# A change to a kernel

A Trainium2 kernel in Tile. Each change is traced through the code before it is run; then its result is given, and at the end why.

## The inputs

From the reference program:

~~~python
D_MODEL = 1024
BATCH = 1
SEQ = 512
DEPTH = 1
GRID_W = 64
CTX_LEN = 256
EPS = 1e-6
MLA_HEADS = 8
MLA_NOPE = 64
MLA_ROPE = 32
MLA_V_HEAD = 64
MLA_Q_LORA = 384
MLA_KV_LORA = 256
MLA_WIDTH = MLA_HEADS * MLA_V_HEAD
MLA_SCALE = (MLA_NOPE + MLA_ROPE) ** -0.5
ROPE_AXIS_DIM = MLA_ROPE // 2
ROPE_THETA = 10000.0
Q_BLOCK = 128
GLA_HEADS = 4
GLA_HEAD_K = 128
GLA_HEAD_V = 128
GLA_KEY = GLA_HEADS * GLA_HEAD_K
GLA_VALUE = GLA_HEADS * GLA_HEAD_V
GLA_QSCALE = GLA_HEAD_K ** -0.5
GATE_RANK = 16
GATE_NORM = 16.0
GLA_CHUNK = 64
D_FF = 2816
CONV_W = 3
IN_SPLITS = (MLA_Q_LORA, MLA_KV_LORA, MLA_ROPE, GLA_KEY, GLA_KEY, GLA_VALUE, GLA_VALUE, 2 * GATE_RANK, 2 * D_MODEL)
IN_COLS = sum(IN_SPLITS)
kernel_name = "hybrid_mla_gla_convglu_dit"
_drawn_inputs = setup_inputs
def setup_inputs(seed: int = 0) -> dict:
    key = jax.random.key(seed)
    ks = jax.random.split(key, 24)
    f32 = jnp.float32
    def normal(k, shape, s=1.0):
        return s * jax.random.normal(k, shape, f32)
    def dense(k, shape, fan_in, gain=1.0):
        return normal(k, shape, gain * fan_in ** -0.5)
    def norm_gain(k, shape):
        return 1.0 + normal(k, shape, 0.05)
    return {
        "x": normal(ks[0], (BATCH, SEQ, D_MODEL)),
        "c": normal(ks[1], (BATCH, D_MODEL)),
        "ctx": normal(ks[2], (BATCH, CTX_LEN, D_MODEL)),
        "c_ctx": normal(ks[3], (D_MODEL,)),
        "w_ada": dense(ks[4], (DEPTH, D_MODEL, 6 * D_MODEL), D_MODEL, 0.5),
        "b_ada": normal(ks[5], (DEPTH, 6 * D_MODEL), 0.01),
        "norm1_g": norm_gain(ks[6], (DEPTH, D_MODEL)),
        "w_in": dense(ks[7], (DEPTH, D_MODEL, IN_COLS), D_MODEL),
        "q_norm_g": norm_gain(ks[8], (DEPTH, MLA_Q_LORA)),
        "w_uq": dense(ks[9], (DEPTH, MLA_Q_LORA, MLA_HEADS * (MLA_NOPE + MLA_ROPE)), MLA_Q_LORA),
        "kv_norm_g": norm_gain(ks[10], (DEPTH, MLA_KV_LORA)),
        "w_ukv": dense(ks[11], (DEPTH, MLA_KV_LORA, MLA_HEADS * (MLA_NOPE + MLA_V_HEAD)), MLA_KV_LORA),
        "gla_w_decay": dense(ks[12], (DEPTH, 2, GATE_RANK, GLA_KEY), GATE_RANK),
        "gla_b_decay": normal(ks[13], (DEPTH, 2, GLA_KEY), 0.1),
        "gla_norm_g": norm_gain(ks[14], (DEPTH, GLA_HEAD_V)),
        "w_br_mla": dense(ks[15], (DEPTH, MLA_WIDTH, D_MODEL), MLA_WIDTH),
        "w_br_gla": dense(ks[16], (DEPTH, GLA_VALUE, D_MODEL), GLA_VALUE),
        "w_out": dense(ks[17], (DEPTH, D_MODEL, D_MODEL), D_MODEL),
        "norm2_g": norm_gain(ks[18], (DEPTH, D_MODEL)),
        "w_up": dense(ks[19], (DEPTH, D_MODEL, 2 * D_FF), D_MODEL),
        "conv_w": dense(ks[20], (DEPTH, CONV_W, CONV_W, D_FF), CONV_W * CONV_W),
        "conv_b": normal(ks[21], (DEPTH, D_FF), 0.01),
        "w_down": dense(ks[22], (DEPTH, D_FF, D_MODEL), D_FF),
        "final_g": norm_gain(ks[23], (D_MODEL,)),
    }
def setup_inputs(seed=0):
    import zlib
    import numpy as np
    out = dict(_drawn_inputs(seed))
    spreads = {}
    factors = {'ctx': 3.775,
     'c_ctx': 3.183,
     'b_ada': 5.415,
     'norm1_g': 4.866,
     'q_norm_g': 8.0,
     'w_uq': 4.111,
     'kv_norm_g': 8.0,
     'gla_w_decay': 3.211,
     'gla_b_decay': 8.0,
     'gla_norm_g': 8.0,
     'norm2_g': 3.533,
     'conv_b': 43.178}
    for name, (base, spread) in spreads.items():
        noise = np.random.default_rng([zlib.crc32(name.encode()), seed]).standard_normal(out[name].shape)
        drawn = base * np.exp(spread * noise) if base else spread * noise
        out[name] = jnp.asarray(drawn.astype(out[name].dtype))
    for name, factor in factors.items():
        out[name] = (out[name] * factor).astype(out[name].dtype)
    return out
~~~

## The kernel

This version passes the check below. Parts that the changes do not touch are left out, as marked.

~~~python
from contextlib import ExitStack
import numpy as np
import concourse.bass as bass
import concourse.tile as tile
from concourse import mybir
from concourse._compat import with_exitstack
F32 = mybir.dt.float32
F32R = mybir.dt.float32r
I32 = mybir.dt.int32
AF = mybir.ActivationFunctionType
ALU = mybir.AluOpType
AX = mybir.AxisListType
T = 512
# ... lines 14 to 16 left out
NH = 8
# ... lines 18 to 23 left out
ATT_SCALE = 96.0 ** -0.5
# ... lines 25 to 36 left out
def _constants():
    k = {}
    i = np.arange(128)
    ident = np.eye(128, dtype=np.float32)
    twice_diag = np.ones((128, 128), np.float32) + ident
    below = ((i[:, None] % 64) < i[None, :64]).astype(np.float32)
    sel = np.zeros((128, 4), np.float32)
    for n in range(4):
        sel[n::32, n] = 1.0
    t = np.arange(T)
    inv = (np.float32(10000.0) ** (-np.arange(0, 16, 2, dtype=np.float32) / np.float32(16))).astype(np.float32)
    ar = (t // 64).astype(np.float32)[:, None] * inv
# ... lines 49 to 58 stand in the diff
NCONST = 128 * 2 + 64 + 4
@with_exitstack
def block_kernel(ctx: ExitStack, tc: tile.TileContext, p, out):
    nc = tc.nc
    pinned, behind = set(), {}
    class Engine:
        def __init__(self, name, eng):
            self.name, self.eng = name, eng
        def __getattr__(self, op):
            fn = getattr(self.eng, op)
            def call(*args, **kw):
                if self.name in behind:
# ... lines 71 to 75 left out
    V, A, G, PE, SY = (Engine("V", nc.vector), Engine("A", nc.scalar), Engine("G", nc.gpsimd),
                       Engine("PE", nc.tensor), Engine("SY", nc.sync))
    cnt = [0]
    def tl(pool, shape, dt, tag, bufs=None):
        cnt[0] += 1
        kw = {} if bufs is None else {"bufs": bufs}
        return pool.tile(shape, dt, name=f"{tag}_{cnt[0]}", tag=tag, **kw)
    cpool = ctx.enter_context(tc.tile_pool(name="cpool", bufs=1))
    small = ctx.enter_context(tc.tile_pool(name="small", bufs=2))
    s4 = ctx.enter_context(tc.tile_pool(name="s4", bufs=30))
# ... lines 86 to 92 left out
    def S4(shape, dt=F32R):
        return tl(s4, shape, dt, "s4")
    def S4f():
        return S4([128, 1024], F32)
    def sm(n, tag, bufs=2):
        return tl(small, [128, n], F32, tag, bufs)
# ... lines 99 to 102 left out
    def f(ap):
        return ap.bitcast(F32)
    def tt(eng, out_, a, b, op):
        return eng.tensor_tensor(out=out_, in0=a, in1=b, op=op)
    def sub(eng, out_, a, b):
        eng.tensor_tensor(out=out_, in0=a, in1=b, op=ALU.subtract)
    def split(hi, lo, src, eng=None):
        A.copy(hi, src)
        sub(eng or G, lo, src, f(hi))
    def mm3(o, sh, sl, mh, ml, first, last):
        PE.matmul(o, lhsT=sh, rhs=mh, start=first, stop=False)
        PE.matmul(o, lhsT=sh, rhs=ml, start=False, stop=False)
        return PE.matmul(o, lhsT=sl, rhs=mh, start=False, stop=last)
# ... lines 116 to 119 left out
    def grp(ap, a):
        return ap.rearrange("p (a b) -> p a b", a=a)
# ... lines 122 to 125 left out
    def rstd(ss, n, inv_n):
        v, r, t = sm(n, f"rv{n}"), sm(n, f"rr{n}"), sm(n, f"rt{n}")
        V.tensor_scalar(out=v, in0=ss, scalar1=inv_n, scalar2=EPS, op0=ALU.mult, op1=ALU.add)
        V.tensor_scalar(out=r.bitcast(I32), in0=v.bitcast(I32), scalar1=-0.5, scalar2=1597463007.0,
                        op0=ALU.mult, op1=ALU.add)
        V.tensor_scalar(out=v, in0=v, scalar1=-0.5, scalar2=None, op0=ALU.mult)
        for _ in range(3):
# ... lines 133 to 140 left out
    def rstd_exp(ss, n, inv_n, v=None):
        r, t = sm(n, f"rr{n}"), sm(n, f"rt{n}")
        if v is None:
            v = sm(n, f"rv{n}")
            V.tensor_scalar(out=v, in0=ss, scalar1=-0.5 * inv_n, scalar2=-0.5 * EPS, op0=ALU.mult, op1=ALU.add)
        A.activation(r, v, AF.Ln, scale=-2.0)
        A.activation(r, r, AF.Exp, scale=-0.5)
# ... lines 148 to 161 left out
    def load_cols(w, c0, n=128, k0=0, k1=KT):
        r = raw_tile()
        load[0] = SY.dma_start(out=k3(r, k1 - k0, n), in_=w[:, k0:k1, c0:c0 + n])
        return r
    def split_w(r, n=1024, eng=None):
        h, l = whl()
        split(h[:, 0:n], l[:, 0:n], r[:, 0:n], eng)
        return h, l
    cst = tl(cpool, [128, NCONST], F32, "cst")
# ... lines 171 to 189 left out
    def mod_part(c0, acc, tile_):
        for k0 in (0, 4):
            r3 = k3(tile_(), 4, 256)
            SY.dma_start(out=r3, in_=w_ada[:, k0:k0 + 4, c0:c0 + 256])
            for k in range(4):
                c_ = csilu[:, k0 + k:k0 + k + 1]
                if k0 + k == 0:
                    V.tensor_scalar(out=acc, in0=r3[:, k, :], scalar1=c_, scalar2=None, op0=ALU.mult)
                else:
                    V.scalar_tensor_tensor(out=acc, in0=r3[:, k, :], scalar=c_, in1=acc, op0=ALU.mult, op1=ALU.add)
        return acc
    def mod_steps(c0, acc, tile_):
        r_ = [k3(tile_(), 4, 256) for _ in range(2)]
        for i in range(2):
            load[0] = SY.dma_start(out=r_[i], in_=w_ada[:, 4 * i:4 * i + 4, c0:c0 + 256])
# ... lines 205 to 225 left out
    def mp_tile():
        return sm(256, "mp", 2)
# ... lines 228 to 235 left out
    def mod_begin(tile_, acc=None):
        begun.append(mod_part(3072 + len(begun) * 256, mp_tile() if acc is None else acc, tile_))
# ... lines 238 to 241 left out
    hTh = [S4([128, 2, 512]) for _ in range(4)]
    hTl = [S4([128, 2, 512]) for _ in range(4)]
# ... lines 244 to 250 left out
    def proj(w, ps, tokens=lat, n=512):
        wh, wl = k3(w[0], 8, 128), k3(w[1], 8, 128)
        for k in range(KT):
            h_, l_ = tokens(k)
            last = mm3(ps[:, 0:n], wh[:, k, :], wl[:, k, :], h_, l_, k == 0, k == 7)
        return last
    LF = S4([128, 1024])
    lfs = LF[:, 0:768]
    wst = S4([128, 1024])
    oT = [None] * 4
    masks = S4f()
    cstat2, filler = masks[:, 0:512], masks[:, 512:1024]
    cstat = [grp(cstat2[:, 256 * i:256 * i + 256], KT) for i in range(2)]
    with tc.tile_pool(name="e1", bufs=1) as e1:
        def EK(n=768, dt=F32):
# ... lines 266 to 272 stand in the diff
        V.memset(cstat2, 0.0)
        V.memset(filler, 1.0)
        G.memset(f(wst), 0.0)
        def load_rows(eng, name, k):
            src = p[name]
            if name == "c_ctx":
                src = src.rearrange("(a b) -> a b", b=128)
            elif name == "gla_b_decay":
                src = src[0].rearrange("x (a b) -> (x a) b", b=128)
            else:
                src = src.rearrange("x (a b) -> (x a) b", b=128)
            r0 = ROW0[name]
            eng.dma_start(out=pk[r0:r0 + k, :] if r0 < NROW1 else pk2[r0 - NROW1:r0 - NROW1 + k, :], in_=src)
        ada, wraw, wj, xs, wq_raw, wkv_raw = {}, {}, {}, {}, [], []
        def load_ada(j):
            ada[j] = S4([128, 8, 128], F32), k3(raw_tile(), 8, 128)
            for i in range(2):
                SY.dma_start(out=ada[j][i], in_=w_ada[:, :, i * 1024 + j * 128:i * 1024 + j * 128 + 128])
        def load_w(j):
            wraw[j] = EK()
            SY.dma_start(out=wraw[j][:, 0:640], in_=w_in[:, j, CQ:CQ + 640])
        def load_x(t):
            xs[t] = S4([128, 1024], F32)
            src = p["x"][0, t * 128:(t + 1) * 128, :] if t < 4 else p["ctx"][0, (t - 4) * 128:(t - 3) * 128, :]
            SY.dma_start(out=xs[t], in_=src)
        def load_wq(k):
            wq_raw.append(EK())
            SY.dma_start(out=wq_raw[k], in_=w_uq[:, k, :])
        def load_wkv(k):
            wkv_raw.append(raw_tile())
            SY.dma_start(out=wkv_raw[k], in_=w_ukv[:, k, :])
        kvw = [[S4([128, 4, 256]) for _ in range(2)] for _ in range(2)]
        wpair = []
        def split_latents(j, parts=(0, 1)):
            r = wraw[j]
            if j % 2 == 0 and 0 in parts:
                wpair[:] = whl()
            wj[j] = [w[:, j % 2 * 384:j % 2 * 384 + 384] for w in wpair]
            both = (([kvw[j // 4][i][:, j % 4, :] for i in range(2)], r[:, 384:640]), (wj[j], r[:, 0:384]))
            for i in parts:
                (h_, l_), w = both[i]
                if len(parts) == 1 and i == 1:
                    V.tensor_copy(h_, w)
                    sub(G, l_, w, f(h_))
                else:
                    split(h_, l_, w)
        wqh, wql = [], []
# ... lines 320 to 331 stand in the diff
                wkv[s] = (S4([128, 1024]), S4([128, 1024])) if s else whl()
            r4 = wkv_raw[k].rearrange("p (h s d) -> p h s d", h=8, s=2)[:, :, s, :]
            hv, lv = [grp(w[:, k * 512:(k + 1) * 512], 8) for w in wkv[s]]
            A.copy(hv, r4)
            sub(G, lv, r4, f(hv))
        def load_misc():
            src = k3(raw_tile(), 8, 128)
            SY.dma_start(out=src[:, :, 0:32], in_=w_in[:, :, CKR:CKR + 32])
            for x in range(2):
                SY.dma_start(out=src[:, :, 64 + 32 * x:80 + 32 * x], in_=w_in[:, :, CLOW + 16 * x:CLOW + 16 * x + 16])
            return src
        def split_misc(src):
            mh, ml_ = S4([128, 8, 128]), S4([128, 8, 128])
            sw_i = src[:, :, 0:32].rearrange("p k (a s d) -> p k a s d", a=2, s=2)
            sw_o = src[:, :, 32:64].rearrange("p k (a s d) -> p k a s d", a=2, s=2)
            lo_o = src[:, :, 64:128].rearrange("p k (x u d) -> p k x u d", x=2, u=2)
# ... lines 348 to 350 left out
            split(mh, ml_, src, V)
            return mh, ml_
        mr = []
        def misc_copy():
            mr.append(S4f())
            for d in range(2):
                A.copy(mr[0][64 * d:64 * d + 32, 0:512], mps[0][64 + 32 * d:96 + 32 * d, :])
        def misc_parts():
            for d in range(2):
                rw = slice(64 * d, 64 * d + 32)
                G.tensor_copy(lfs[rw, 0:512], mr[0][rw, 0:512])
                sub(G, lfs[64 * d + 32:64 * d + 64, 0:512], mr[0][rw, 0:512], f(lfs[rw, 0:512]))
        def decay_weights():
            r, wd2 = S4f(), S4([128, 2, 512])
            for d in range(2):
                SY.dma_start(out=r[64 * d:64 * d + 16, 0:512], in_=p["gla_w_decay"][0, d])
            for d in range(2):
                yield
                rw = slice(64 * d, 64 * d + 16)
                G.tensor_copy(wd2[rw, 0, :], r[rw, 0:512])
                yield
                sub(G, wd2[rw, 1, :], r[rw, 0:512], f(wd2[rw, 0, :]))
                for n in range(3):
                    SY.dma_start(out=f(wst)[64 * d + 16 * n:64 * d + 16 * n + 16, 512 * d:512 * d + 512],
                                 in_=f(wd2)[rw, n % 2, :])
        junk = tl(e1, [128, 1024], mybir.dt.bfloat16, "ph", 2)
        def squared(t0):
            ss = sm(2, "ssx2")
            for t in range(2):
                A.activation(junk, xs[t0 + t], AF.Square, accum_out=ss[:, t:t + 1])
# ... lines 381 to 386 left out
        two, single = [p2(), p2()], [pb() for _ in range(4)]
        accK, accQ, accR, mp = *two, single[0], single[3]
# ... lines 389 to 408 left out
        def columns(j, ctx_, t0, n):
            tps[0] += not ctx_
            tp = (mp if j < 6 else single[2])[:, j % 2 * 256:j % 2 * 256 + 256] if ctx_ else single[1 + tps[0] % 2]
# ... lines 412 to 414 left out
        def modulated(j, ctx_, t0, n, tp):
            ht = EP()
            A.activation(ht[:, 0:128 * n], tp[:, 0:128 * n], AF.Identity, scale=scc[:, j, ctx_:ctx_ + 1],
                         bias=shc[:, j, ctx_:ctx_ + 1])
            h_, l_ = cxt(j) if ctx_ else lat(j, t0 * 128, n * 128)
            V.tensor_copy(h_, ht[:, 0:128 * n])
            sub(V, l_, ht[:, 0:128 * n], f(h_))
        def kv_w(j, k):
            return [kvw[j // 4][i][:, j % 4, k * 128:(k + 1) * 128] for i in range(2)]
        def kv_latents(j, a, b):
            h_, l_ = lat(j, a, b - a)
            for k in range(2):
                mm3(kb_[k][:, a:b], *kv_w(j, k), h_, l_, j == 0 and a == 0, j == 7)
        def q_latents(j, a, b, k0=0, k1=3):
            h_, l_ = lat(j, a, b - a)
            for k in range(k0, k1):
                ws = slice(k * 128, (k + 1) * 128)
                mm3(qb_[k][:, a:b], wj[j][0][:, ws], wj[j][1][:, ws], h_, l_, j == 0 and a == 0, j == 7)
        def fill(ps, n, width=256):
            for _ in range(n):
                mm(ps[:, 0:width], filler[:, 0:128], filler[:, 0:width])
        pinned |= {"PE", "V", "A", "G", "SY"}
        for name, k in ROWS[0:4]:
            load_rows(A, name, k)
        SY.dma_start(out=cst[:, 0:132], in_=p["consts"][:, 0:132])
# ... lines 440 to 449 left out
        ps_ = single[1]
# ... lines 451 to 454 left out
        se, sc_ = sm(16, "se", 1), sm(16, "sc_", 1)
        A.activation(se, cc, AF.Exp, scale=-1.0)
        V.tensor_scalar(out=se, in0=se, scalar1=1.0, scalar2=None, op0=ALU.add)
# ... lines 458 to 461 left out
        G.tensor_copy(cstat[1][:, :, 2:4], cstat[0][:, :, 0:2])
        ss = squared(0)
        PE.transpose(single[2][:, 0:NROW1], pk[0:NROW1, :], ident[0:NROW1, 0:NROW1])
        fill(accK, 1)
        V.tensor_copy(pcol[:, 16:NROW1], single[2][:, 16:NROW1])
# ... lines 467 to 502 left out
        def extra_loads(j):
            if j == 1:
                for name, k in ROWS[4:]:
                    load_rows(G, name, k)
                for (dst, a, b) in ((pw[:, 0, :], 0, 128), (pw[0:70, 1, :], 128, 198)):
                    G.dma_start(out=dst, in_=p["conv_w"][0].rearrange("a b (c d) -> (a b c) d", d=128)[a:b])
                load_ada(4)
                load_w(4)
            elif j == 2:
                load_ada(5)
                load_w(5)
                load_x(4)
                load_x(5)
                SY.dma_start(out=cst[:, 132:NCONST], in_=p["consts"][:, 132:NCONST])
            elif j == 3:
                load_ada(6)
                load_w(6)
                load_ada(7)
                load_w(7)
# ... lines 522 to 530 stand in the diff
                    load_wkv(k)
        def context(a, b):
            tp = [columns(kt, 1, 0, 2) for kt in range(a, b)]
            for kt in range(a, b):
                modulated(kt, 1, 0, 2, tp[kt - a])
        mraw_, ssc = [], sm(2, "ssx2")
        for j in range(1, 8):
            n = j + 1
            if n < 8:
                tp = columns(n, 0, 0, 4)
                rows = modulation(n)
            if j in (5, 6):
# ... lines 543 to 546 left out
            if j == 5:
                ps_ = single[2 - tps[0] % 2]
# ... lines 549 to 564 left out
            if j in (3, 4):
                A.activation(junk, xs[j + 1], AF.Square, accum_out=ssc[:, j - 3:j - 2])
            if j == 3:
                for _ in range(2):
                    cTh.append(S4([128, 4, 256]))
                    cTl.append(S4([128, 4, 256]))
# ... lines 571 to 574 left out
        pinned.discard("SY")
        def spread(ps, r_, n):
            for t in range(n):
                mm(ps[:, t * 128:(t + 1) * 128], r_[:, t:t + 1].broadcast_to([128, 128]), ident)
# ... lines 579 to 584 left out
        kvLh, kvLl, kvC = S4([128, 2, 512]), S4([128, 2, 512]), S4([128, 4, 256])
# ... lines 586 to 593 left out
        def misc(i, k0=0, k1=KT):
            tokens, n = ((lat, 512), (cxt, 256))[i]
            for k in range(k0, k1):
                h_, l_ = tokens(k)
                mm3(mps[i], mwh[:, k, :], mwl[:, k, :], h_, l_, k == 0, k == 7)
        def misc_out(i):
            n = (512, 256)[i]
            for d in range(2):
                src = mps[i][64 + 32 * d:96 + 32 * d, :]
                hi = lfs[64 * d:64 * d + 32, 512 * i:512 * i + n]
                A.copy(hi, src)
                sub(V, lfs[64 * d + 32:64 * d + 64, 512 * i:512 * i + n], src, f(hi))
        VV = [S4([128, 1024]) for _ in range(6)]
        kps, turn = [None], [1]
# ... lines 608 to 630 stand in the diff
            for (a, b, n) in ((0, 512, 0), (512, 768, 1)):
                for k in range(2):
                    ws = slice(k * 512 + pr * 128, k * 512 + (pr + 1) * 128)
                    mh, ml = kvl(k)[n]
                    mm3(kp[:, a:b], wkv[0][0][:, ws], wkv[0][1][:, ws], mh, ml, k == 0, k == 1)
        def key_parts(i):
            kp = kps[0][64 * i:64 * i + 64, 0:768]
            A.copy(kTh[i][0:64, :], kp)
            sub(V, kTl[i][0:64, :], kp, f(kTh[i][0:64, :]))
        def values(t, ps):
            for k in range(2):
                sh, sl = kvl(k, t)
                mm3(ps, sh, sl, *[w[:, k * 512:(k + 1) * 512] for w in wkv[1]], k == 0, k == 1)
        def values_out(t, ps):
            v4 = VV[t].rearrange("p (r b d) -> p r b d", r=4, b=4)
            p4 = ps.rearrange("p (r i d) -> p r i d", r=4, i=2)
            A.copy(v4[:, :, 0::3, :], p4)
            sub(V, v4[:, :, 1:3, :], p4, f(v4[:, :, 0::3, :]))
        q2s, P, open_, exped_ = {}, {h: [] for h in range(NH)}, [], []
        def scores(h, n):
            i, q2 = h % 2, q2s[h]
            cs = slice(n * 128, (n + 1) * 128)
            sp = wide()
            for (a, b) in ((0, 512), (512, 768)):
                mm3(sp[:, a:b], q2[:, 0, cs], q2[:, 1, cs], kTh[i][:, a:b], kTl[i][:, a:b], True, True)
            mx, rs = sm(1, "mx", 4), sm(1, "rs", 4)
# ... lines 657 to 670 stand in the diff
        def heads_out(h, po):
            i, pr = h % 2, h // 2
            if i == 0:
                oT[pr] = S4([128, 2, 512])
            rw, ro = slice(64 * i, 64 * i + 64), slice(64 - 64 * i, 128 - 64 * i)
            hi, lo = oT[pr][rw, 0, :], oT[pr][rw, 1, :]
            A.copy(hi, po[rw, :])
            sub(V, lo, po[rw, :], f(hi))
            tt(V, lo, po[ro, :], f(lo), ALU.add)
        def turned(h, s):
            half, kk = divmod(s, 3)
            tp = single[s % 2]
# ... lines 683 to 686 left out
            ph, pl = tl(e1, [128, 512], F32R, "ph", 2), tl(e1, [128, 512], F32R, "pl", 2)
            A.copy(ph, tp)
            sub(V, pl, tp, f(ph))
# ... lines 690 to 700 left out
        def gla_v_load(i):
            graw.append(S4f())
            SY.dma_start(out=k3(graw[i], 2, 512), in_=w_in[:, 2 * i:2 * i + 2, CGV:CGV + 512])
        def gla_v_split(k):
            if k % 2 == 0:
                whl_[:] = whl()
            wv.append([w[:, k % 2 * 512:k % 2 * 512 + 512] for w in whl_])
            split(*wv[k], graw[k // 2][:, k % 2 * 512:k % 2 * 512 + 512])
        whl_ = []
        def gla_v(t, k0=0, k1=KT):
            if k0 == 0:
                if t % 2 == 0:
                    glav.append(S4([128, 2, 512], F32))
                gps[t] = two[1 - t // 2][:, t % 2 * 512:t % 2 * 512 + 512] if t < 4 else pb()
            for k in range(k0, k1):
                sh, sl = tok(k, t)
                glv[0] = mm3(gps[t], sh, sl, *wv[k], k == 0, k == 7)
            if k1 == KT:
                A.copy(glav[t // 2][:, t % 2, :], gps[t])
        def between(h, s):
            n = ((0, 1, 2, None, 3, None), (None, 0, 1, 2, 3, None))[h % 2][s]
            even = h % 2 == 0
            if h + 2 < NH and even and s == 5:
                key_parts(1)
# ... lines 725 to 741 stand in the diff
            if h == 2:
                next(dw, None)
            if h == 4 and s > 1:
                gla_v_load(s - 2)
            for k in range(KT):
                if (h, s) == gla_steps[k]:
                    gla_v_split(k)
            if (h, s) == (1, 2):
                pinned.add("G")
                misc_parts()
                pinned.discard("G")
            if h == 0 and s < 2:
                values(4 + s, single[3])
                values_out(4 + s, single[3])
            if (h, s) == (6, 5):
                begun.append(mp_tile())
                m0.append(mod_steps(3072, begun[0], raw_tile))
                next(m0[0])
                behind["SY"] = load[0]
            if h == 7:
# ... lines 762 to 768 stand in the diff
        qA, qB, qC = S4([128, 2, 512]), S4([128, 2, 512]), S4([128, 2, 512])
        qch = [qA[:, 0, :], qA[:, 1, :], qC[:, 0, :]]
        qcl = [qB[:, 0, :], qB[:, 1, :], qC[:, 1, :]]
        sums = single[3]
        mps[0], mps[1] = single[2], sums[:, 0:256]
        vk = sm(4, "rv4")
        vq = sm(6, "rv6")
        def q_latent(k):
            g_ = col("q_norm_g", k)
            A.activation(qch[k], qb_[k], AF.Copy, scale=g_)
            V.scalar_tensor_tensor(out=qcl[k], in0=qb_[k], scalar=g_, in1=f(qch[k]), op0=ALU.mult, op1=ALU.subtract)
        def ctx_latents(a, b):
            for j in range(a, b):
                h_, l_ = cxt(j)
                mm3(cb_[0], *kv_w(j, 0), h_, l_, j == 0, False)
                mm3(cb_[1], *kv_w(j, 1), h_, l_, False, j == 7)
        sk, sq = [EK() for _ in range(2)], []
# ... lines 786 to 792 left out
        sq.append(EK())
        A.activation(sq[0][:, 0:512], qb_[0], AF.Square)
        rk = rstd_exp(None, 4, None, vk)
        spread(sums, rk, 4)
        split_wq(1)
        ctx_latents(4, 8)
        for k in (1, 2):
            sq.append(EK())
# ... lines 801 to 804 left out
        A.copy(rb[:, 0:512], sums)
        for k in range(2):
            V.scalar_tensor_tensor(out=kn[k][:, 0:512], in0=kb_[k], scalar=col("kv_norm_g", k), in1=rb[:, 0:512],
                                   op0=ALU.mult, op1=ALU.mult)
            if k == 0:
                sc = EK()
                A.activation(sc[:, 0:512], single[1], AF.Square)
            A.copy(kvLh[:, k, :], kn[k][:, 0:512])
        for k in range(2):
            sub(V, kvLl[:, k, :], kn[k][:, 0:512], f(kvLh[:, k, :]))
        misc(0, 0, 3)
        q_latent(1)
        q_latent(2)
        totals(sums, sq[0:1], 4)
        totals(sums[:, 4:], [sc, sc[:, 256:]], 2)
        misc(0, 3, 8)
        scaled(vq[:, 0:4], sums[:, 0:4], 384)
        scaled(vq[:, 4:6], sums[:, 4:6], 256)
# ... lines 823 to 833 stand in the diff
        for a in (0, 32):
            tt(V, rot2[32 - a:64 - a, 0:512], mps[0][a:a + 32, :], ksin[a:a + 32, :], ALU.mult)
        for k in range(2):
# ... lines 837 to 846 stand in the diff
        kTh, kTl = [EK(768, F32R), EK(768, F32R)], [EK(768, F32R), EK(768, F32R)]
        A.copy(kTh[0][64:128, :], rot[0:64, :])
# ... lines 849 to 863 stand in the diff
        normed(1)
        for w in (kTh, kTl):
            V.tensor_copy(w[1][64:128, :], f(w[0])[64:128, :])
        values_out(1, single[3])
        scores(0, 2)
        normed()
        values_out(2, single[1])
        exped()
        scores(0, 3)
        normed()
        values(3, single[2])
        step = turned(0, 0)
        exped()
        values_out(3, single[2])
        normed()
        pinned.discard("G")
        pend = None
        for h in range(NH):
            po = single[2 + h % 2]
            for s in range(6):
                next_ = turned(h + (s == 5), (s + 1) % 6) if (h, s) != (NH - 1, 5) else None
# ... lines 885 to 891 left out
    def sigmoid(dst, ps):
        A.activation(dst, ps, AF.Exp, scale=-1.0)
        A.activation(dst, dst, AF.Ln, bias=1.0)
        return A.activation(dst, dst, AF.Exp, scale=-1.0)
    yT = [None] * GH
    m1 = [None] * 4
    gt1 = S4([128, 1024], F32)
    G.dma_start(out=gt1, in_=p["b_ada"][0:1, 2048:3072].broadcast_to([128, 1024]))
    gate_ = ctx.enter_context(tc.tile_pool(name="gate", bufs=1))
    gt2 = tl(gate_, [128, 1024], F32, "gt2")
    G.memset(gt2, 0.0)
    SY.dma_start(out=gt2[0:1, :], in_=p["b_ada"][0:1, 5120:6144])
    def gate_part(j, pool):
        acc = gt2[:, j * 256:j * 256 + 256]
        for k0 in (0, 4):
            r3 = k3(tl(pool, [128, 1024], F32, "wa", 2), 4, 256)
            SY.dma_start(out=r3, in_=w_ada[:, k0:k0 + 4, 5120 + j * 256:5376 + j * 256])
            for k in range(4):
                V.scalar_tensor_tensor(out=acc, in0=r3[:, k, :], scalar=csilu[:, k0 + k:k0 + k + 1], in1=acc,
                                       op0=ALU.mult, op1=ALU.add)
    with tc.tile_pool(name="egl", bufs=1) as eg:
        smask = LF[:, 768:1024].bitcast(mybir.dt.bfloat16)
        pinned.add("G")
        G.memset(smask, 1.0)
        G.memset(grp(smask, 4)[:, :, 0:1], 0.0)
        pinned.discard("G")
# ... lines 918 to 923 left out
        def proj_kq(h):
# ... lines 925 to 929 left out
            A.copy(gk, kp[:, 0:768])
            wq = split_w(load_cols(w_in, CGQ + h * 128))
            qp = pb()
            key_end[0] = proj(wq, qp)
            gq = tl(eg, [128, 512], F32, "gq", 1)
            A.activation(gq, qp, AF.Copy, scale=GQ_SCALE)
            return gk, gq
        def decay(h):
# ... lines 938 to 945 left out
            for t1, t2, z in ((T1, T2, z2), (C1, C2, c2)):
                for d in range(2):
                    bd = col("gla_b_decay", 4 * d + h)
                    A.activation(t1[:, d, :], z[d], AF.Abs, bias=bd)
                    V.tensor_scalar(out=t2[:, d, :], in0=z[d], scalar1=bd, scalar2=0.0, op0=ALU.add, op1=ALU.min)
                A.activation(t1, t1, AF.Exp, scale=-1.0)
                A.activation(t1, t1, AF.Ln, bias=1.0)
                sub(V, t2, t2, t1)
# ... lines 954 to 958 left out
            for d, (mi, la, tot) in enumerate(((63, 127, 255), (64, 0, 0))):
                B4 = grp(T1[:, d, :], 4)
                V.tensor_copy(ml[:, 0, 4 * d:4 * d + 4], B4[:, :, mi])
                V.tensor_copy(ml[:, 1, 4 * d:4 * d + 4], B4[:, :, la])
                sub(V, grp(T2[:, d, :], 4), B4, B4[:, :, mi:mi + 1].broadcast_to([128, 4, 128]))
                V.tensor_scalar(out=C2[:, d, :], in0=C1[:, d, :], scalar1=C1[:, d, tot:tot + 1], scalar2=-1.0,
                                op0=ALU.subtract, op1=ALU.mult)
            sub(V, ml[:, 2, :], ml[:, 1, :], ml[:, 0, :])
            A.activation(ml, ml, AF.Exp, scale=1.0 / 16)
            A.activation(T1, T2, AF.Exp, scale=1.0 / 16)
            A.activation(T2, T2, AF.Exp, scale=-1.0 / 16)
            A.activation(C1, C2, AF.Exp, scale=1.0 / 16)
# ... lines 971 to 973 left out
        def apply(kq, dec):
            gk, gq = kq
            T1, T2, C1, C2, ml = dec
            Qp, Qi = S4([128, 2, 512], F32), S4([128, 2, 512], F32)
            tt(G, C1, rep(gk[:, 512:768], 2), C1, ALU.mult)
# ... lines 979 to 985 left out
        def to_tokens(dec, Q):
# ... lines 987 to 992 left out
            V.tensor_copy(C2, grp(tc_, 2))
# ... lines 994 to 996 left out
            A.copy(T1[:, 0, 0:384], tp[:, 0:384])
            A.copy(T1[:, 1, 128:512], tp[:, 640:1024])
            tt(V, g8(Qi), g8(Qp), each(ml[:, 0, :], 128), ALU.mult)
        def states(h, dec):
# ... lines 1001 to 1009 left out
            for d in range(2):
                A.copy(St[:, d, ORDER[d][0], :], up[:, d * 512:d * 512 + 128])
# ... lines 1012 to 1018 left out
        def output(h, dec, Q, St):
            K = dec[1]
            Qp, Qi = Q
            xy = grp(p2(), 4)
            lo_, hi_ = slice(0, 64), slice(64, 128)
            for t in range(4):
                xt = xy[:, t, :]
                c0, c1 = slice(t * 128, t * 128 + 64), slice(t * 128 + 64, t * 128 + 128)
                cs = slice(t * 128, t * 128 + 128)
                mm(grp(xt[hi_, :], 2)[:, :, lo_], K[:, 1, c1], Qp[:, 1, cs])
                mm(xt[lo_, 64:192], K[:, 0, c0], Qp[:, 0, cs])
                mm(xt[hi_, 64:128], K[:, 0, c1], Qp[:, 0, c1])
                mm(xt[lo_, 0:64], K[:, 1, c0], Qp[:, 1, c0])
# ... lines 1032 to 1035 left out
            for hf in range(2):
                rw = slice(64 * hf, 64 * hf + 64)
                V.copy_predicated(grp(Am, 4)[rw, :, rw], below.bitcast(I32).rearrange("p (a b) -> p a b", a=1)[rw]
# ... lines 1039 to 1047 left out
            so = sm(4, "so")
            V.tensor_reduce(out=so, in_=grp(on, 4), op=ALU.add, axis=AX.X)
            ro = rstd_exp(so, 4, 1.0 / 128)
            tt(V, grp(on, 4), grp(op, 4), each(ro, 128), ALU.mult)
# ... lines 1052 to 1060 left out
        def gate_out(h, on, gr):
# ... lines 1062 to 1066 left out
            yT[h] = S4([128, 2, 512])
            split(yT[h][:, 0, :], yT[h][:, 1, :], gr, V)
        def merge_mla(j):
# ... lines 1070 to 1076 left out
            for k in range(4):
                mm3(bm, k3(wbm[0], 4, 128)[:, k, :], k3(wbm[1], 4, 128)[:, k, :], oT[k][:, 0, :], oT[k][:, 1, :], k == 0,
                    k == 3)
            if j % 2 == 0:
                m1[j // 2] = S4([128, 2, 512], F32)
# ... lines 1082 to 1129 left out
    for t in range(4):
        SY.dma_start(out=x2[t], in_=p["x"][0, t * 128:(t + 1) * 128, :])
    mg = [None] * 8
    wo = []
    def load_wo(k, tile_=raw_tile):
        r = tile_()
        load[0] = SY.dma_start(out=r, in_=w_out[:, k, :])
        h_, l_ = S4([128, 1024]), S4([128, 1024])
        split(h_, l_, r, V if k in (5, 7) else G)
        wo.append((h_, l_))
    def up_weights(i):
        return split_w(load_cols(w_up, FF + i * 128)), split_w(load_cols(w_up, i * 128))
    def up_mm(w, ps, a, b):
        for w_, p_ in zip(w, ps):
            wh, wl = k3(w_[0], 8, 128), k3(w_[1], 8, 128)
            for k in range(KT):
                mm3(p_[:, a:b], wh[:, k, :], wl[:, k, :], h2h[k // 2][:, k % 2, a:b], h2l[k // 2][:, k % 2, a:b],
                    k == 0, k == 7)
    with tc.tile_pool(name="emg", bufs=1) as em_:
# ... lines 1149 to 1154 left out
        for j in range(8):
# ... lines 1156 to 1161 left out
            for k in range(4):
                bg_ = mm3(bg, k3(wbg[0], 4, 128)[:, k, :], k3(wbg[1], 4, 128)[:, k, :], yT[k][:, 0, :], yT[k][:, 1, :], k == 0,
# ... lines 1164 to 1168 left out
            mg[j] = S4([128, 2, 512])
# ... lines 1170 to 1180 left out
            if j == 6:
                m_, gh, gl = mp_tile(), *[tl(em_, [128, 1024], F32R, "xn", 3) for _ in range(2)]
                with tc.issue_after(si.ins):
                    A.copy(m_, begun[7])
                    A.copy(gh, gsum)
                sub(V, gl, gsum, f(gh))
# ... lines 1187 to 1199 left out
        h2h = [S4([128, 2, 512]) for _ in range(4)]
        h2l = [S4([128, 2, 512]) for _ in range(4)]
        def w_out_norm(t):
            cs = slice(t * 128, (t + 1) * 128)
            mp = p2()
            for k in range(8):
                for half in range(2):
                    hs = slice(half * 512, (half + 1) * 512)
                    mm3(mp[:, hs], mg[k][:, 0, cs], mg[k][:, 1, cs], wo[k][0][:, hs], wo[k][1][:, hs], k == 0, k == 7)
# ... lines 1209 to 1213 left out
            s2 = sm(1, "s2")
            A.activation(xn, x2[t], AF.Square, accum_out=s2)
# ... lines 1216 to 1245 left out
        w0.append([])
        for c0 in (FF + 256, 256):
            h_, l_ = S4([128, 1024]), S4([128, 1024])
            split(h_, l_, load_cols(w_up, c0))
            w0[2].append((h_, l_))
        z0 = p2()
        ps0.append((z0[:, 0:512], z0[:, 512:1024]))
# ... lines 1253 to 1258 left out
    with tc.tile_pool(name="eff", bufs=1) as ef:
        def up_out(i, ps):
# ... lines 1261 to 1265 left out
            A.activation(ac, gp, AF.Identity, scale=cw(0, 0), bias=col("conv_b", i))
            g3 = gp.rearrange("p (r c) -> p r c", c=64)
            a3 = ac.rearrange("p (r c) -> p r c", c=64)
            for dy in (-1, 0, 1):
                for dx in (-1, 0, 1):
                    if dy == 0 and dx == 0:
                        continue
                    r0, r1 = max(0, -dy), 8 - max(0, dy)
                    c0, c1 = max(0, -dx), 64 - max(0, dx)
                    V.scalar_tensor_tensor(out=a3[:, r0:r1, c0:c1], in0=g3[:, r0 + dy:r1 + dy, c0 + dx:c1 + dx],
                                           scalar=cw(dy, dx), in1=a3[:, r0:r1, c0:c1], op0=ALU.mult, op1=ALU.add)
            gelu.append(A.activation(ac, ac, AF.Gelu))
            if i >= 2 * NP:
                tt(V, ac, vp, ac, ALU.mult)
                hid[i] = S4([128, 2, 512])
                split(hid[i][:, 0, :], hid[i][:, 1, :], ac, V)
            elif i % 2 == 0:
                edge[0] = tl(ef, [128, 1280], F32, "edge", 1)
                z = grp(edge[0], 5)
                tt(V, z[:, 0::4, :], grp(vp, 2), grp(ac, 2), ALU.mult)
                sub(G, z[:, 2, :], z[:, 0, :], z[:, 4, :])
            else:
                z = grp(edge[0], 5)
                second.append(tl(kept, [128, 768], F32, "second", NP))
                q = grp(second[-1], 3)
                tt(V, q[:, 0::2, :], grp(vp, 2), grp(ac, 2), ALU.mult)
                tt(G, z[:, 1, :], z[:, 4, :], q[:, 2, :], ALU.add)
                sub(G, z[:, 3, :], z[:, 1, :], z[:, 0, :])
                sub(G, q[:, 1, :], q[:, 0, :], z[:, 3, :])
                first.append((S4([128, 1024]), S4([128, 1024])))
                split(*first[-1], edge[0][:, 0:1024], V)
        def weight_sums(n):
            r = [tl(ef, [128, 1024], F32, "rawd", 2) for _ in range(2)]
            for i in range(2):
                SY.dma_start(out=r[i], in_=w_down[:, 2 * n + i, :])
            b11, b12, b21, b22 = [z[:, x:x + 512] for z in r for x in (0, 512)]
            sub(V if n else G, b11, b12, b11)
            sub(V if n else G, b12, b22, b12)
            sub(G, b22, b22, b11)
            sub(G, b21, b21, b22)
# ... lines 1306 to 1308 left out
        for i in range(3, NF):
# ... lines 1310 to 1313 left out
            if i == 12:
                gh, gl = split_w(gt2, eng=V)
# ... lines 1316 to 1318 left out
                A.copy(gt2, gp)
            n = (i - 4) // 2
            if 0 <= n < NP:
                with tc.issue_after(load[0].ins):
                    if i % 2 == 0:
                        made = weight_sums(n)
                    else:
                        for k in range(2):
                            SY.dma_start(out=sums_[n][:, k * 1024:k * 1024 + 1024], in_=made[k])
# ... lines 1328 to 1332 left out
        def product(ps, hl, c, w, b, start, stop):
            for t in range(2):
                cs, bs = slice(c + t * 128, c + t * 128 + 128), slice(b, b + 512)
                done[0] = mm3(ps[t], hl[0][:, cs], hl[1][:, cs], w[0][:, bs], w[1][:, bs], start, stop)
# ... lines 1337 to 1341 left out
        def back_hl(n):
            return whl() if n else (S4([128, 1024]), S4([128, 1024]))
        def back_weights(n):
            r = back_raw(n)
            load[0] = SY.dma_start(out=r, in_=w_down[:, 2 * n + 1, :])
            w = back_hl(n)
            split(*w, r, V)
            if n % 2 == 0:
                k = min(2, NP - n)
                r = back_raw(n)
                for i in range(k):
                    SY.dma_start(out=r[:, 512 * i:512 * i + 512], in_=sums_[n + i][:, 1024:1536])
                h_, l_ = back_hl(n)
                split(h_[:, 0:512 * k], l_[:, 0:512 * k], r[:, 0:512 * k], V)
                t4[0] = h_, l_
            h_, l_ = S4([128, 768]), S4([128, 768])
            split(h_, l_, second[n], V)
            return w, t4[0], (h_, l_)
# ... lines 1360 to 1364 left out
        for n in range(NP):
            r = raw_()
            SY.dma_start(out=r[:, 0:512], in_=w_down[:, 2 * n, 0:512])
            SY.dma_start(out=r[:, 512:1024], in_=sums_[n][:, 1536:2048])
            wa = split_w(r, eng=G if n < 2 else V)
            r = raw_()
            SY.dma_start(out=r, in_=sums_[n][:, 0:1024])
            wb = split_w(r, eng=G if n < 2 else V)
# ... lines 1373 to 1377 left out
            if n == 0:
                for k in range(NF - NL, NF):
                    last.append(S4f())
                    load[0] = SY.dma_start(out=last[-1], in_=w_down[:, k, :])
            elif n in (1, 2, 4, 5):
                r = last[len(wl_)]
                with tc.issue_after(done[0].ins):
                    tt(V, r, r, gt2, ALU.mult)
                    wl_.append((S4([128, 1024]), S4([128, 1024])))
                    split(*wl_[-1], r, V)
            if n == NP - 3:
                bw.append(back_weights(0))
        u1, u2, u7, c22 = halves(S4f()), halves(S4f()), halves(S4f()), halves(S4f())
        for t in range(2):
            A.copy(u1[t], p1[t])
# ... lines 1393 to 1409 left out
        x2 = [S4f() for _ in range(4)]
        for n in range(NP):
            if n:
                bw.append(back_weights(n))
            if n == NP - 4:
                with tc.issue_after(load[0].ins):
                    for t in (2, 3, 0, 1):
                        SY.dma_start(out=x2[t], in_=x2_[t])
                    SY.dma_start(out=fg, in_=p["final_g"].rearrange("(a b) -> a b", a=1).broadcast_to([128, 1024]))
# ... lines 1419 to 1423 left out
        def gated(t, half, src, plus):
            hs = slice(512 * half, 512 * half + 512)
            if src is not None:
                tt(V, plus, src, plus, ALU.add)
# ... lines 1428 to 1438 left out
        for t in range(4):
            acc.append(halves(p2()) if t < 2 else [pb(), pb()])
        def down(k, t, half, w, a=0, n=512):
            cs, hs = slice(t * 128, (t + 1) * 128), slice(half * 512 + a, half * 512 + a + n)
            mm3(acc[t][half][:, a:a + n], hid[k][:, 0, cs], hid[k][:, 1, cs], w[0][:, hs], w[1][:, hs], k == NF - NL,
# ... lines 1444 to 1446 left out
        for t in range(4):
# ... lines 1448 to 1450 left out
            ss = sm(len(parts), f"ssf{len(parts)}")
# ... lines 1452 to 1455 left out
            for i, (a, b) in enumerate(parts):
# ... lines 1457 to 1466 left out
                else:
                    cs = slice(t * 128, (t + 1) * 128)
                    rest = pb()[:, 0:256]
                    for n in range(NL):
                        hd, w = hid[NF - NL + n], wl_[n]
                        mm3(rest, hd[:, 0, cs], hd[:, 1, cs], w[0][:, a:b], w[1][:, a:b], n == 0, n == NL - 1)
# ... lines 1473 to 1517 left out
~~~

## The check

Each version is built for the chip and then run in the instruction-level simulator with its race detector on. The run must end, and the outputs must be finite and agree with the reference within bounds. A version can fail by a data race, a semaphore race, a deadlock, NaN or inf, wrong values, a read of memory that it has not written, or a refusal by the build. The simulator fills memory that was never written with NaN and refuses most reads of bytes that still belong to an earlier tile. Tile gives a tile its slot at its first write; tiles of one tag take their slots in the order in which the code first writes them, while other ready work may be reordered; a deadlock over slots is found when the kernel is built.

## Change 1, to the kernel above

~~~diff
--- before.py
+++ after.py
@@ -49,10 +49,7 @@
     ac = (t % 64).astype(np.float32)[:, None] * inv
     cos = np.concatenate([np.cos(ar), np.cos(ar), np.cos(ac), np.cos(ac)], 1).astype(np.float32)
     sin = np.concatenate([-np.sin(ar), np.sin(ar), -np.sin(ac), np.sin(ac)], 1).astype(np.float32)
-    qt = np.zeros((128, T), np.float32)
-    qt[0:64] = ATT_SCALE
-    qt[64:96] = cos.T * np.float32(ATT_SCALE)
-    qt[96:128] = -sin.T * np.float32(ATT_SCALE)
+    qt = np.concatenate([np.tile(cos.T, (4, 1)), np.tile(-sin.T, (4, 1))], 1).astype(np.float32)
     kt = np.concatenate([cos.T, cos.T, -sin.T, sin.T], 0).astype(np.float32)
     return np.ascontiguousarray(
         np.concatenate([ident, sel, twice_diag, below, qt, kt], 1).astype(np.float32))
@@ -266,7 +263,7 @@
             return tl(e1, [128, n], dt, "kT", 4)
         def EP():
             return tl(e1, [128, 768], F32, "P", 4)
-        qtab = tl(e1, [128, 512], F32, "qtab")
+        qtab = tl(e1, [128, 1024], F32, "qtab")
         X0 = tl(e1, [128, 512], F32, "X", 1)
         pk, pk2, pw = X0[:, 0:128], X0[:, 128:256], grp(X0[:, 256:512], 2)
         kcos, ksin = tl(e1, [128, 512], F32, "pl", 2), tl(e1, [128, 512], F32, "pl", 2)
@@ -320,12 +317,12 @@
         def split_wq(k):
             r3 = grp(wq_raw[k], 8)
             h_, l_ = whl()
-            h3, l3 = grp(h_, 8), grp(l_, 8)
-            for (a, b, c) in ((0, 96, 0), (96, 128, 64)):
-                A.copy(h3[:, :, a:b], r3[:, :, c:c + b - a])
-                sub(V, l3[:, :, a:b], r3[:, :, c:c + b - a], f(h3[:, :, a:b]))
-            wqh.append(h3)
-            wql.append(l3)
+            for (c0, a, b) in ((0, 0, 64), (512, 64, 96)):
+                h3, l3 = [grp(w[:, c0:c0 + 8 * (b - a)], 8) for w in (h_, l_)]
+                A.copy(h3, r3[:, :, a:b])
+                sub(V, l3, r3[:, :, a:b], f(h3))
+            wqh.append(h_)
+            wql.append(l_)
         wkv = {}
         def split_wkv(s, k):
             if k == 0:
@@ -522,9 +519,9 @@
             elif j == 4:
                 for k in range(2):
                     load_wq(k)
-                SY.dma_start(out=qtab, in_=p["consts"][:, NCONST:NCONST + 512])
-                SY.dma_start(out=kcos[0:64, :], in_=p["consts"][0:64, NCONST + 512:NCONST + 1024])
-                SY.dma_start(out=ksin[0:64, :], in_=p["consts"][64:128, NCONST + 512:NCONST + 1024])
+                SY.dma_start(out=qtab, in_=p["consts"][:, NCONST:NCONST + 1024])
+                SY.dma_start(out=kcos[0:64, :], in_=p["consts"][0:64, NCONST + 1024:NCONST + 1536])
+                SY.dma_start(out=ksin[0:64, :], in_=p["consts"][64:128, NCONST + 1024:NCONST + 1536])
                 mraw_.append(load_misc())
                 load_wq(2)
                 for k in range(2):
@@ -608,23 +605,28 @@
         def wide():
             turn[0] += 1
             return two[turn[0] % 2]
-        def q_mm(h, qp):
+        def q_mm(c0, qp):
             for k in range(3):
-                mm3(qp, wqh[k][:, h, :], wql[k][:, h, :], qch[k], qcl[k], k == 0, k == 2)
-        def q_table(qp):
-            X = tl(e1, [128, 512], F32, "X", 1)
-            tt(V, X, qp, qtab, ALU.mult)
-            return X
-        def q_parts(h, X):
-            q2 = S4([128, 2, 512])
-            A.copy(q2[:, 0, :], X)
-            sub(G if h else V, q2[:, 1, :], X, f(q2[:, 0, :]))
-            q2s[h] = q2
-        def q_out(h, qp):
-            q_parts(h, q_table(qp))
-        def prep_q(h, qp):
-            q_mm(h, qp)
-            q_out(h, qp)
+                mm3(qp, wqh[k][:, c0:c0 + 128], wql[k][:, c0:c0 + 128], qch[k], qcl[k], k == 0, k == 2)
+        rope = []
+        def q_rope(qp):
+            rope[:] = [S4([128, 2, 512]) for _ in range(2)]
+            for i in range(2):
+                tt(V, f(rope[i][:, 1, :]), qp, qtab[:, 512 * i:512 * i + 512], ALU.mult)
+            for r in rope:
+                A.copy(r[:, 0, :], f(r[:, 1, :]))
+        def q_rope_low(eng):
+            for r in rope:
+                sub(eng, r[:, 1, :], f(r[:, 1, :]), f(r[:, 0, :]))
+        def q_rows(h):
+            q2s[h] = S4([128, 2, 512])
+            r0 = h % 4 * 32
+            for i in range(2):
+                SY.dma_start(out=f(q2s[h])[64 + 32 * i:96 + 32 * i, :, :], in_=f(rope[i])[r0:r0 + 32, :, :])
+        def q_parts(h, qp):
+            src, q2 = qp[h % 2 * 64:h % 2 * 64 + 64, :], q2s[h]
+            A.copy(q2[0:64, 0, :], src)
+            sub(V, q2[0:64, 1, :], src, f(q2[0:64, 0, :]))
         def keys(pr):
             kp = wide()
             kps[0] = kp
@@ -657,14 +659,15 @@
             V.tensor_reduce(out=mx, in_=sp[:, 0:768], op=ALU.max, axis=AX.X, negate=True)
             pt = EP() if n < 2 else raw_tile()[:, 0:768]
             P[h].append(pt)
-            open_.append((pt, rs, sp, mx))
+            open_.append((pt, rs, sp, mx, n))
         def exped():
-            for pt, rs, sp, mx in open_:
-                A.activation(pt, sp[:, 0:768], AF.Exp, bias=mx, accum_out=rs)
+            for pt, rs, sp, mx, n in open_:
+                A.activation(mx, mx, AF.Copy, scale=rqs[:, n:n + 1])
+                A.activation(pt, sp[:, 0:768], AF.Exp, bias=mx, scale=rqs[:, n:n + 1], accum_out=rs)
             exped_.extend(open_)
             open_.clear()
         def normed(n=4):
-            for pt, rs, sp, mx in exped_[:n]:
+            for pt, rs, *_ in exped_[:n]:
                 V.reciprocal(rs, rs)
                 G.tensor_scalar(out=pt, in0=pt, scalar1=rs, scalar2=1.0, op0=ALU.mult, op1=ALU.mult)
             del exped_[:n]
@@ -725,17 +728,22 @@
             exped()
             if h + 1 < NH and n is not None:
                 scores(h + 1, n)
-            if h + 2 < NH and even and s == 5:
-                prep_q(h + 2, single[3])
-            if h + 2 < NH and not even and s == 1:
-                q_parts(h + 2, X_[0])
+            if h + 2 < NH and even and s == 4:
+                q_mm(64 * h + 128, single[3])
+                for x in (h + 2, h + 3):
+                    q_parts(x, single[3])
             if h > 0 and s == (2, 0)[h % 2]:
                 heads_out(*pend)
-            if h + 2 < NH and not even and s == 0:
+            if (h, s) == (1, 0):
                 qp = wide()[:, 0:512]
-                q_mm(h + 2, qp)
-                X_[0] = q_table(qp)
+                q_mm(640, qp)
+                q_rope(qp)
             normed()
+            if (h, s) == (1, 1):
+                q_rope_low(G)
+            if h + 2 < NH and even and s == 3:
+                for x in (h + 2, h + 3):
+                    q_rows(x)
             if h + 2 < NH and (h % 2, s) == (0, 3):
                 keys(h // 2 + 1)
                 key_parts(0)
@@ -762,7 +770,7 @@
                 gla_v(*gla_fill[s])
                 for _ in range(2 if s else 0):
                     next(m0[0], None)
-        dw, X_ = decay_weights(), [None]
+        dw = decay_weights()
         gla_steps = [(4, 5), (5, 0), (5, 5), (6, 0), (6, 3), (6, 4), (6, 5), (7, 0)]
         gla_fill = [(0, 0, 2), (0, 2, 4), (0, 4, 6), (0, 6, 8), (1, 0, 4), (1, 4, 8)]
         cb_ = [single[1][:, 0:256], single[1][:, 256:512]]
@@ -823,11 +831,13 @@
         rq = rstd_exp(None, 6, None, vq)
         split_wq(2)
         spread(sums, rq[:, 4:6], 2)
-        spread(single[0], rq[:, 0:4], 4)
+        rqs = sm(4, "rqs", 1)
+        V.tensor_scalar(out=rqs, in0=rq[:, 0:4], scalar1=ATT_SCALE, scalar2=None, op0=ALU.mult)
         A.copy(rb[:, 0:256], sums[:, 0:256])
         for s_ in (0, 1):
             for k in range(2):
                 split_wkv(s_, k)
+        q_mm(512, two[1][:, 512:1024])
         q_mm(0, two[1][:, 0:512])
         rot, rot2, kc = EP(), EP(), kn[0]
         tt(V, rot[0:64, 0:512], mps[0][0:64, :], kcos[0:64, :], ALU.mult)
@@ -837,10 +847,13 @@
             V.scalar_tensor_tensor(out=kc[:, 256 * k:256 * k + 256], in0=cb_[k], scalar=col("kv_norm_g", k),
                                    in1=rb[:, 0:256], op0=ALU.mult, op1=ALU.mult)
         A.copy(kvC[:, 0:2, :], kc[:, 0:512].rearrange("p (k n) -> p k n", k=2))
-        tt(V, qtab, qtab, single[0], ALU.mult)
+        q_rope(two[1][:, 512:1024])
         sub(V, kvC[:, 2:4, :], kc[:, 0:512].rearrange("p (k n) -> p k n", k=2), f(kvC[:, 0:2, :]))
         misc(1)
-        q_out(0, two[1][:, 0:512])
+        q_rope_low(V)
+        for x in (0, 1):
+            q_rows(x)
+        q_parts(0, two[1][:, 0:512])
         tt(V, rot[0:64, 0:512], rot[0:64, 0:512], rot2[0:64, 0:512], ALU.add)
         keys(0)
         A.copy(rot[0:64, 512:768], mps[1][0:64, :])
@@ -849,15 +862,13 @@
         sub(V, kTl[0][64:128, :], rot[0:64, :], f(kTh[0][64:128, :]))
         values(0, single[0])
         key_parts(0)
-        q_mm(1, single[1])
         misc_out(1)
         key_parts(1)
         values_out(0, single[0])
         misc_copy()
-        X1 = q_table(single[1])
+        q_parts(1, two[1][:, 0:512])
+        values(1, single[3])
         scores(0, 0)
-        q_parts(1, X1)
-        values(1, single[3])
         scores(0, 1)
         values(2, single[1])
         exped()
~~~

### Trace

**1. The diff in order.**
- `_constants`: `qt` goes from 128×512 to 128×1024 (cos tiled four times, then −sin), which moves `kt` by 512 columns.
- `qtab`: 512 to 1024 columns of F32, 2 KiB more per partition.
- `split_wq`: packs the 64-wide parts at 0:512 and the 32-wide parts at 512:768.
- Loads: `qtab` takes 1024 columns, and kcos/ksin come from `NCONST + 1024`.
- `q_table`/`q_out`/`prep_q` and tag "X" reuse go. `q_rope`, `q_rope_low`, `q_rows` and a new `q_parts` come, with two extra "s4" tiles per rope group.
- `exped`: scales `mx` and the exponent by `rqs[:, n]`.
- `between`: nope matmul for two heads at even s=4, DMA rows at even s=3, rope at (1,0) and (1,1).
- Prologue: `rqs` replaces the spread into single[0], `q_mm(512, …)` fills two[1] columns 512:1024, and head 1 is taken from the same bank as head 0.

**2. Constants.** cos.T is 32×512, so `np.tile(cos.T, (4, 1))` is 128×512 and the pair 128×1024. `kt` then spans NCONST+1024 to NCONST+1536, the slice loaded. The declaration of the DRAM tensor is left out. Its first 324 columns are unchanged.

**3. Weight packing.** `grp(wq_raw[k], 8)` is [128, 8, 96]. The first trip writes columns 0:512 as 8×64, and the second writes 512:768 as 8×32. Are columns 768:1024, never written, ever read? The starts are 0, 512 and 640 in the prologue and at (1,0), and `64 * h + 128` = 128, 256, 384 for h = 0, 2, 4. The last column read is 767.

**4. Head mapping.** At h=4, c0=384 holds heads 6 and 7. `h % 2 * 64` picks PSUM rows 0:64 and 64:128. Rope column 512 starts head 0 and 640 starts head 4, so `h % 4 * 32` picks rows 0, 32, 64, 96. Rows 64:96 receive q·cos and 96:128 receive q·(−sin), as the old table gave with its duplicated columns 64:96. All 128 rows of `q2s[h]`, in both halves, are written by `q_rows` and `q_parts`.

**5. The rope tile.** Does the low part read a lost value? `f(r[:, 1, :])` holds the product, the copy rounds it to half 0, and the subtraction replaces half 1 in place, element for element. `q_rows(2)` and `q_rows(3)` run at (0,3), before `rope[:]` is renewed at (1,0). Heads 4 to 7 copy after `q_rope_low(G)` at (1,1), at (2,3) and (4,3). These are same-size F32 copies on the SY queue, so no cast arises. Semaphores come from Tile, which follows the tile accesses.

**6. The scale.** Old scores used q times rstd times ATT_SCALE. `rqs` is rq times ATT_SCALE, positive, with the token on the partition and chunk n in column n. The removed `spread(single[0], rq[:, 0:4], 4)` placed chunk t at columns t·128, confirming that layout. `mx` is −max(sp); after scaling the exponent is rqs·(sp − max), so its maximum is near 0. The softmax is the same. `rqs` has its own tag with one buffer, so no later rstd takes it. AF.Copy with a pointer scale is already the form in `q_latent`, and ACTIVATE takes [128,1] scale and bias operands in the Trainium skill's ScalarE page. Multiplying after the matmul leaves the relative error of the hi/lo split alone.

**7. Operands of `q_parts`.** Head 1 reads PSUM rows 64:128 and SBUF rows 0:64 and writes rows 0:64. Only one input is in PSUM, and it goes to VectorE, not GpSimd. The rope product also has one PSUM input. The low part on G reads SBUF only. The quadrant hazard concerns two SBUF tensor inputs that start in different quadrants, which does not occur here.

**8. PSUM in the prologue.** `q_mm(512)` and `q_mm(0)` occupy separate 2 KiB banks of two[1], so neither start flag clears the other's group. turn starts at 1: `keys(0)` takes two[0], and `scores(0, 0)` takes two[1]. `q_parts(1, two[1][:, 0:512])` comes before `scores(0, 0)`. misc_out and misc_copy still precede `values(1, single[3])`.

**9. Changed parity of `wide()`.** The calls at (3,0) and (5,0) vanish. Could a scores tile be overwritten before `exped`? An even head calls scores at s=0, 1, 2, keys at s=3, scores at s=4, and each step begins with `exped()`. At most one wide call lies between a score and its exp. `key_parts(1)` at s=5 reads the s=3 buffer, and only the s=4 call, on the other buffer, intervenes. The extra call at (1,0) follows an empty slot.

**10. single[3] at even s=4.** `heads_out` of the previous odd head reads it at s=2. For h=0, values 4 and 5 leave it at s=1. The next odd head's `po` begins afterwards in program order.

**11. Slots of "s4", 30.** Around `q_rope` in the prologue: hT 8, wst, masks 2, cT 4, misc weights 2, kvL/kvC 3, qA to qC 3, wkv 2, making 24, plus rope 2 = 26. q2 0 and 1 make 28, and `misc(1)`, between them in code, frees six.

At (2,3): 8 + 3 + 3 + 3 + rope 2 + q2(3) 1 + VV 6 + oT 1 + decay 2 = 29, and two more want 31 if masks is still held. Is that a cycle? The shortage is met by q2(3), whose last reader is `scores(3, 3)` at (2,4). That step takes no new s4 tile, and SY is unpinned.

**12. The tightest point, (4,3).** 8 + 3 + 3 + 3 + rope 2 + q2(5) 1 + VV 6 + oT 2 + graw 1 = 29 before q2 6 and 7. q2(7) can wait for `scores(5, 3)` at (4,4), which needs neither. The next graw waits for the rope tiles, freed by the same DMAs. Then `q_mm(384)` ends qA to qC. No release found depends on the waiting tile.

**13. Space.** qtab grows by 2 KiB and rqs is tiny. The total cannot be formed, since several pool lines are left out.

**14. Weighing.** No wrong index, unwritten byte or unordered access was found. The riskiest new access is the DMA that fills rows 64:128 of `q2s[h]` from `rope`. It is closed by `r0 = h % 4 * 32` with the renewal of `rope` only after heads 2 and 3 are copied. The remaining doubts are unseen s4 holders and 2 KiB of SBUF. The forecast is a pass.

Verdict before the run: it passes the check (chance of passing: 82 in 100).

### Result

The version deadlocked.

~~~text
DeadlockException: Deadlock detected!
Tile s4_135_755 (needed by I-1168, InstTensorCopy from kernel.py::70) is waiting for a slot of tag 's4' of pool 's4' (bufs=30); all of that tag's slots are held by s4_100_505, s4_11_83, s4_128_748, s4_129_749, s4_12_84, s4_130_750, s4_131_751, s4_132_752, s4_133_753, s4_134_754, s4_137_757, s4_138_758, s4_139_759, s4_13_85, s4_14_86, s4_15_87, s4_164_940, s4_165_941, s4_168_972, s4_169_973, s4_16_88, s4_171_1008, s4_176_1049, s4_17_89, s4_18_90, s4_19_91, s4_20_92, s4_97_502, s4_98_503, s4_99_504.
If the tiles on a line above must be live at the same time, raise bufs= for their tag or give some of them another tag.
  line 1525, in kernel: with tile.TileContext(nc, **TC_KW) as tc:
~~~

## Trying a fix

`s4_135` is `VV[4]`, needed by `values_out(4 + s, single[3])` at (0,0). The 30 holders, recounted: `hTh`/`hTl` 8, `LF`, `wst`, context tiles 97-100, `kvLh`/`kvLl`/`kvC` 128-130, `VV[0..3]` 131-134, `qA`/`qB`/`qC` 137-139, `wkv[1]` 164-165, rope 168-169, `q2s[1]` 171, `mr` 176. None is released before later work on the pinned engines. The change added the rope pair, so `VV[4]` and `VV[5]` make 32. Heads 2 and 3 also need two slots at (0,3), and a rope slot kept through (3,0) would leave none for `oT[1]`. The repair needs fewer holders without more SBUF: keep only rope products, in one tile for heads 0-3 and in the finished `qtab` for heads 4-7; split after the row DMA; put `mr` in the idle tag "X".

~~~diff
--- before.py
+++ after.py
@@ -350,5 +350,5 @@
         mr = []
         def misc_copy():
-            mr.append(S4f())
+            mr.append(tl(e1, [128, 512], F32, "X", 1))
             for d in range(2):
                 A.copy(mr[0][64 * d:64 * d + 32, 0:512], mps[0][64 + 32 * d:96 + 32 * d, :])
@@ -610,22 +610,20 @@
                 mm3(qp, wqh[k][:, c0:c0 + 128], wql[k][:, c0:c0 + 128], qch[k], qcl[k], k == 0, k == 2)
         rope = []
-        def q_rope(qp):
-            rope[:] = [S4([128, 2, 512]) for _ in range(2)]
+        def q_rope(qp, dst):
+            rope[:] = [dst]
             for i in range(2):
-                tt(V, f(rope[i][:, 1, :]), qp, qtab[:, 512 * i:512 * i + 512], ALU.mult)
-            for r in rope:
-                A.copy(r[:, 0, :], f(r[:, 1, :]))
-        def q_rope_low(eng):
-            for r in rope:
-                sub(eng, r[:, 1, :], f(r[:, 1, :]), f(r[:, 0, :]))
+                tt(V, dst[:, 512 * i:512 * i + 512], qp, qtab[:, 512 * i:512 * i + 512], ALU.mult)
         def q_rows(h):
             q2s[h] = S4([128, 2, 512])
             r0 = h % 4 * 32
             for i in range(2):
-                SY.dma_start(out=f(q2s[h])[64 + 32 * i:96 + 32 * i, :, :], in_=f(rope[i])[r0:r0 + 32, :, :])
+                SY.dma_start(out=f(q2s[h])[64 + 32 * i:96 + 32 * i, 1, :],
+                             in_=rope[0][r0:r0 + 32, 512 * i:512 * i + 512])
         def q_parts(h, qp):
             src, q2 = qp[h % 2 * 64:h % 2 * 64 + 64, :], q2s[h]
             A.copy(q2[0:64, 0, :], src)
             sub(V, q2[0:64, 1, :], src, f(q2[0:64, 0, :]))
+            A.copy(q2[64:128, 0, :], f(q2[64:128, 1, :]))
+            sub(V, q2[64:128, 1, :], f(q2[64:128, 1, :]), f(q2[64:128, 0, :]))
         def keys(pr):
             kp = wide()
@@ -738,8 +736,6 @@
                 qp = wide()[:, 0:512]
                 q_mm(640, qp)
-                q_rope(qp)
+                q_rope(qp, qtab)
             normed()
-            if (h, s) == (1, 1):
-                q_rope_low(G)
             if h + 2 < NH and even and s == 3:
                 for x in (h + 2, h + 3):
@@ -848,8 +844,7 @@
                                    in1=rb[:, 0:256], op0=ALU.mult, op1=ALU.mult)
         A.copy(kvC[:, 0:2, :], kc[:, 0:512].rearrange("p (k n) -> p k n", k=2))
-        q_rope(two[1][:, 512:1024])
+        q_rope(two[1][:, 512:1024], S4f())
         sub(V, kvC[:, 2:4, :], kc[:, 0:512].rearrange("p (k n) -> p k n", k=2), f(kvC[:, 0:2, :]))
         misc(1)
-        q_rope_low(V)
         for x in (0, 1):
             q_rows(x)
~~~

At (0,1) the live tiles come to 30, with one rope tile and no `mr`. At (0,3) they are 28 plus `q2s[2]` and `q2s[3]`, again 30, and at (3,0) `oT[1]` is the thirtieth. At (2,3) the decay tiles can drain independently, and at (4,3) `keys(3)` releases three. SBUF does not grow. The risks are zero spare slots, an unseen reader of `mr` or tag "X", and a fault that the deadlock hid, such as space or precision. Chance of passing: 77 in 100.

The patched version passed the check.

The run confirms that the three measures together remove the deadlock; no hunk was tested alone, and the patched version was not run on a chip. The patch cures the fault. It gives up the once-per-group split: rows 64:128 are again rounded for each head on A, and their low part is now subtracted on V. One sentence of the try is loose: not every holder has its last reader on the pinned engines. The rope pair is last read by DMAs on SY, which is unpinned by then, and it is the slot order that holds those DMAs back. That tag "X" is idle and that nothing else reads `mr` rested on left-out lines. A separate tag for `rope` is another place, if SBUF has room.

## Why change 1 failed

Tiles of one tag get their first writes in code order, by the check's stated rule. The rope pair is freed only by `q_rows(2)` and `q_rows(3)`, whose DMAs first write tiles of the same tag that stand behind `VV[4]`. The other holders do not help, because their last readers also stand in the code after the write of `VV[4]` and are held behind it by the order of the pinned engines or by what they wait for, for instance `values(5, single[3])` for `wkv[1]` and `scores(1, 3)` for `q2s[1]`. So the wait closes on itself. Before the change there was no such pair: 28 tiles were held, and the last two `VV` tiles filled the tag exactly.

On a chip. The build stops while the instructions are being ordered, so no program exists and nothing reaches a chip.

The trace in hindsight. Step 11 went wrong. It counted the prologue and then (2,3), and never (0,0), where `VV[4]` is first written. It also held that `misc(1)` "frees six", counting the four context tiles among them, but the message still lists those.

The printed `proj(w, ps, tokens=lat, n=512)` and `A.copy(gk, kp[:, 0:768])` show that the later gated-attention keys cover 256 more columns than the 512 latent tokens, so the context tiles plausibly live past this phase.

Step 11 also counted `masks`, which the message does not list. Its (2,3) sum and step 12's (4,3) sum omit the context tiles, so "No release found depends on the waiting tile" rested on wrong sums. Step 11's search for a cycle asked only about slots for `q2s`, not whether `rope` outlives the `VV` writes that come before `q_rows(2)`.

To carry over. When a change adds long-lived tiles to a shared tag, count the holders at every first write up to their last reader. Check too whether that reader must itself first write a tile of the same tag that stands later in the order, or must wait in some other way for the write that lacks a slot.
